# A change to a kernel

A Trainium2 kernel in raw Bass. Each change is traced through the code before it is run; then its result is given, and at the end why.

## The inputs

From the reference program:

~~~python
D_MODEL = 1024
BATCH = 1
SEQ = 512
DEPTH = 2
GRID_W = 64
CTX_LEN = 256
HEAD_DIM = 64
FOURIER_GROUPS = 4
FOURIER_GROUP_DIM = 64
FOURIER_WIDTH = FOURIER_GROUPS * FOURIER_GROUP_DIM
RET_HEADS = 4
RET_DK = 64
RET_DV = 64
RET_QK_WIDTH = RET_HEADS * RET_DK
RET_WIDTH = RET_HEADS * RET_DV
RET_CHUNK = 128
ATT_HEADS = 8
ATT_KV_HEADS = 2
ATT_GROUP = ATT_HEADS // ATT_KV_HEADS
ATT_WIDTH = ATT_HEADS * HEAD_DIM
ATT_KV_WIDTH = ATT_KV_HEADS * HEAD_DIM
WINDOW = 128
ATT_BLOCK = 128
KEY_SPAN = ATT_BLOCK + 2 * WINDOW
D_MIX = FOURIER_WIDTH + RET_WIDTH + ATT_WIDTH
D_FF = 2816
N_MOD = 9
ROPE_BASE = 10000.0
ROPE_AXIS_PAIRS = HEAD_DIM // 4
NORM_EPS = 1e-6
NEG_INF = -1e30
IN_SIZES = (FOURIER_WIDTH, RET_QK_WIDTH, RET_QK_WIDTH, RET_WIDTH, RET_WIDTH, ATT_WIDTH, ATT_KV_WIDTH, ATT_KV_WIDTH)
IN_OFFSETS = tuple(int(o) for o in np.cumsum(IN_SIZES)[:-1])
D_IN = int(sum(IN_SIZES))
kernel_name = 'hybrid_fourier_retention_swa_macaron_dit'
def setup_inputs(seed: int = 0) -> dict:
    key = jax.random.key(seed)
    ks = jax.random.split(key, 16)
    nrm = jax.random.normal
    f32 = jnp.float32
    x = nrm(ks[0], (BATCH, SEQ, D_MODEL), f32)
    c = nrm(ks[1], (BATCH, D_MODEL), f32)
    ctx = nrm(ks[2], (BATCH, CTX_LEN, D_MODEL), f32)
    c_ctx = nrm(ks[3], (D_MODEL,), f32)
    norm_w = 1.0 + 0.05 * nrm(ks[4], (DEPTH, 3, D_MODEL), f32)
    w_ada = nrm(ks[5], (DEPTH, D_MODEL, N_MOD * D_MODEL), f32) * (0.5 * D_MODEL ** -0.5)
    b_ada = 0.02 * nrm(ks[6], (DEPTH, N_MOD * D_MODEL), f32)
    ffn_w_in = nrm(ks[7], (DEPTH, 2, D_MODEL, 2 * D_FF), f32) * (D_MODEL ** -0.5)
    ffn_w_out = nrm(ks[8], (DEPTH, 2, D_FF, D_MODEL), f32) * (D_FF ** -0.5)
    w_in = nrm(ks[9], (DEPTH, D_MODEL, D_IN), f32) * (D_MODEL ** -0.5)
    w_o = nrm(ks[10], (DEPTH, D_MIX, D_MODEL), f32) * (D_MIX ** -0.5)
    base_logit = jnp.asarray(np.log(2.0 ** (5.0 + np.arange(RET_HEADS)) - 1.0).astype(np.float32))
    ret_decay = base_logit[None, None, :] + 0.1 * nrm(ks[11], (DEPTH, 2, RET_HEADS), f32)
    ret_gn_w = 1.0 + 0.05 * nrm(ks[12], (DEPTH, RET_WIDTH), f32)
    attn_sink = 0.5 * nrm(ks[13], (DEPTH, ATT_HEADS), f32)
    final_norm_w = 1.0 + 0.05 * nrm(ks[14], (D_MODEL,), f32)
    return {'x': x, 'c': c, 'ctx': ctx, 'c_ctx': c_ctx, 'norm_w': norm_w, 'w_ada': w_ada, 'b_ada': b_ada,
            'ffn_w_in': ffn_w_in, 'ffn_w_out': ffn_w_out, 'w_in': w_in, 'w_o': w_o, 'ret_decay': ret_decay,
            'ret_gn_w': ret_gn_w, 'attn_sink': attn_sink, 'final_norm_w': final_norm_w}
def setup_inputs(seed=0):
    import zlib
    import numpy as np
    out = dict(_drawn_inputs(seed))
    spreads = {}
    factors = {'ret_gn_w': 8.0, 'attn_sink': 44.893}
    for name, (base, spread) in spreads.items():
        noise = np.random.default_rng([zlib.crc32(name.encode()), seed]).standard_normal(out[name].shape)
        drawn = base * np.exp(spread * noise) if base else spread * noise
        out[name] = jnp.asarray(drawn.astype(out[name].dtype))
    for name, factor in factors.items():
        out[name] = (out[name] * factor).astype(out[name].dtype)
    return out
~~~

## The kernel

This version passes the check below. Parts that the changes do not touch are left out, as marked.

~~~python
import numpy as np
import concourse.bass as bass
from concourse import mybir
from contextlib import ExitStack
P = 128
D = 1024
KD = D // P
SEQ = 512
CTX = 256
TOK = SEQ + CTX
DEPTH = 2
DFF = 2816
# ... lines 13 to 21 left out
F_T, RQ_T, RK_T, RV_T, RG_T, AQ_T, AK_T, AV_T = 0, 2, 4, 6, 8, 10, 14, 15
# ... lines 23 to 59 left out
def transformer(nc, x, c, ctx_in, c_ctx, norm_w, w_ada, b_ada, ffn_w_in, ffn_w_out, w_in, w_o,
# ... lines 61 to 67 left out
    with ctx:
        def sem(name):
            return ctx.enter_context(nc.semaphore(name))
        sizes = dict(h=KD * TOK * 4, xhi=KD * TOK * 4, xlo=KD * TOK * 4, ahi=HALF * TOK * 4,
# ... lines 72 to 80 left out
        a0, x0, m0 = start["ahi"], start["xhi"], start["m"]
# ... lines 82 to 86 left out
        xhi = place("xhi", [P, KD, TOK], f32r, start["xhi"])
        xlo = place("xlo", [P, KD, TOK], f32r, start["xlo"])
# ... lines 89 to 91 left out
        whi = place("whi", [P, 2, HALF, P], f32r, start["whi"])
        wlo = place("wlo", [P, 2, HALF, P], f32r, start["wlo"])
        ada = [place(f"ada{q}", [P, ADA_TILES // ADA_PIECES, 2 * P], f32, at) for q, at in enumerate(
            (start["ada"], start["ada"] + 4096, start["m"] + 2 * TOK * 4, start["m"] + 2 * TOK * 4 + 4096))]
        rstd = place("rstd", [P, TOK], f32, m0)
        tnorm = place("tnorm", [P, 4, TOK], f32, m0 + TOK * 4)
        xfull = place("xfull", [P, 2, TOK], f32, m0 + 3 * TOK * 4)
        gate = place("gate", [P, TOK], f32, m0 + TOK * 4)
# ... lines 100 to 106 stand in the diff
        t0 = a0 + WIN_TILES * TOK * 4
        z = place("z", [P, WIN_TILES, TOK], f32, a0)
        dft_sb = place("dft_sb", [P, 2, SEQ // P, SEQ], f32, t0)
        rope_sb = place("rope_sb", [P, 2, SEQ], f32, m0)
        swapped = place("swapped", [P, SEQ], f32, m0 + 2 * SEQ * 4)
        pq = place("pq", [P, TOK // P, 4 * P], f32, m0)
        vret = place("vret", [P, TOK // P, 2 * P], f32, m0)
        xlo0 = start["xlo"]
        kdk = place("kdk", [P, TOK // P, RH, 2, HD], f32, xlo0 + 4 * TOK * 4)
        qd = [place(f"qd{hd}", [P, TOK], f32, x0 + k * TOK * 4) for hd, k in enumerate((2, 3, 6, 7))]
# ... lines 117 to 120 left out
        sdec = [place(f"sdec{b}", [P, 2, P], f32, t0 + at) for b, at in enumerate((0, 1024, 2048, 14336))]
        osq = place("osq", [P, 2, TOK], f32, x0 + 4 * TOK * 4)
        zt = [a0 + k * TOK * 4 for k in range(WIN_TILES)]
# ... lines 124 to 131 left out
        wfin = place("wfin", [P, D], f32, x0)
        osb = place("osb", [P, 2, D], f32, x0 + D * 4)
        junk = place("junk", [P, D], f32, x0 + 3 * D * 4)
# ... lines 135 to 141 left out
        part = sb("part", [P, 2 * P])
# ... lines 143 to 177 left out
        s_w = [sem(f"weights_ready{s}") for s in range(2)]
        s_unit = [sem(f"unit_done{s}") for s in range(2)]
        s_free = [sem(f"psum_read{s}") for s in range(2)]
# ... lines 181 to 208 left out
        s_xh = sem("xhi_ready")
        s_xn = sem("xn_ready")
# ... lines 211 to 290 left out
        def h_value(m, k):
            if m == 0:
                return 1
            i = max(i for i, ph in enumerate(phases) if ph[2] == m - 1)
# ... lines 295 to 300 left out
        def norm_parts(m):
            cut = SEQ if norm_tokens(m) == TOK else SEQ // 2
            return [(0, cut), (cut, norm_tokens(m))]
        def acc_count(m, part, n):
            base = 2 if m == 0 else (KD + 2) + (KD + 4) * (m - 1) + 2
            return base + n + 1 + (2 * part if m and n >= KD - 2 else 0)
        def sq_count(m, part, n):
            base = 0 if m == 0 else KD + (KD + 2) * (m - 1)
            return base + n + 1 + (2 * part if m and n >= KD - 2 else 0)
# ... lines 310 to 316 stand in the diff
            kind, l, m, hf = phases[i][:4]
            b, in_steps, out_steps = ADA_STEPS.get((l, m % 3 // 2, hf), (0, 0, 0))
            skip = 1 if kind == "in" and hf == 0 else 0
            count = {"in": in_steps, "out": out_steps}.get(kind, 0)
            b += 2 * (in_steps if kind == "out" else 0) - 2 * skip
            runs, at = [], 0
            if skip:
                runs, at = [(0, 1, None, l)], 1
# ... lines 325 to 357 left out
        def _(sp):
# ... lines 359 to 380 left out
            def load_unit(i, s, j, src, wait):
                if wait is not None:
                    sp.wait_ge(s_w[s], wait)
# ... lines 384 to 391 left out
            for i, (kind, l, m, hf, units, kt) in enumerate(phases):
# ... lines 393 to 401 left out
                elif kind == "out":
# ... lines 403 to 409 left out
                if kind in ("in", "out"):
                    for a, e, b, layer in ada_runs(i, units // 2):
# ... lines 412 to 429 left out
                        if kind == "in" and hf == 0 and a == 1 and b is not None:
                            load_step(1, None, layer)
                            sp.wait_ge(s_xn, xn_count(m, 1, KD - 1))
# ... lines 433 to 436 left out
                elif kind == "win":
                    for n in range(WIN_TILES):
                        if n == 4:
                            sp.wait_ge(s_xn, xn_count(m, 1, KD - 1))
# ... lines 441 to 443 left out
                        if AQ_T <= n < AK_T:
                            sp.wait_ge(s_w[n % 2], j0 + n // 2)
# ... lines 446 to 462 left out
            for s in range(2):
                sp.wait_ge(s_free[s], h_value(NS, KD - 2))
# ... lines 465 to 471 left out
        def _(pool):
# ... lines 473 to 475 left out
            def low(out, src, high):
                return nc.gpsimd.tensor_tensor(out, src, high.bitcast(f32), ALU.subtract)
            for l in range(DEPTH):
# ... lines 479 to 488 left out
                for v in range(KV_HEADS):
                    own = slice(HD * v, HD * v + HD)
                    pool.wait_ge(s_kh[l], 2 * v + 2)
                    for half in range(2):
                        low(ak_lo[v][HD * half:HD * half + HD, :], z[own, AK_T, :], ak_hi[v][own, :]
                            ).then_inc(s_kl[l], 1)
                for t in range(GROUP):
                    for v in range(KV_HEADS):
# ... lines 497 to 499 left out
                        low(st[oth, 0:tq], z[own, AQ_T + t, 0:tq], st[own, 0:tq]).then_inc(s_ql[l], 1)
        @blk.tensor
        def _(pe):
            def split_product(s, kt, i, hi, lo, t, before):
                parts = [(0, SEQ)] + ([(SEQ, TOK)] if t == TOK else [])
                last = None
                for k in range(kt):
                    if before is not None:
                        before(k)
                    for n, (w, v) in enumerate(((whi, hi), (whi, lo), (wlo, hi))):
                        for p0, p1 in parts:
                            last = nc.tensor.matmul(pg[s][:, p0:p1], w[:, s, k], v[:, k, p0:p1],
                                                    start=(k == 0 and n == 0), stop=(k == kt - 1 and n == 2))
                last.then_inc(s_unit[s], 1)
            def unit(i, s, j, hi, lo, t, before=None):
                pe.wait_ge(s_w[s], j + (pair0(i) + 1))
                pe.wait_ge(s_free[s], read_value(i, j - 1))
                split_product(s, phases[i][5], i, hi, lo, t, before)
            def ada_fold(t, i):
                pe.wait_ge(s_sum, sum_value(t, i) + ADA_TILES)
                pe.wait_ge(s_mod, i + t // 2)
                for b in range(2):
                    last = nc.tensor.matmul(pa[1][:, 2 * b:2 * b + 2], part[:, b * P:(b + 1) * P], halves,
# ... lines 523 to 526 left out
            for r, n in enumerate((MT, MT, 68)):
# ... lines 528 to 537 left out
            def first_modulation(q):
                pe.wait_ge(s_ada0[q], 32)
                if q >= 2:
                    pe.wait_ge(s_mod, 2 * (q - 1))
                for k in range(KD):
                    j = k % 4
                    last = nc.tensor.matmul(pa[q % 2][32 * j:32 * j + 32, :], cond[:, k], ada_first[q][:, k],
                                            start=(k < 4), stop=(k >= 4))
                last.then_inc(s_ada_first, 1)
            def first_fold(q):
                pe.wait_ge(s_part0[q % 2], q // 2 + 1)
                for t in range(4):
                    last = nc.tensor.matmul(pa[q % 2][:, 2 * t:2 * t + 2],
                                            part_first[:, (4 * q + t) * P:(4 * q + t + 1) * P], fold,
                                            start=True, stop=True)
                last.then_inc(s_fold0, 1)
            pe.wait_ge(s_cond, 1)
            pe.wait_ge(s_ones, 3)
            def square_sums(m, part_):
                p0, p1 = norm_parts(m)[part_]
                pe.wait_ge(s_acc, acc_count(m, part_, KD - 1))
                nc.tensor.matmul(pn[:, 512 * part_:512 * part_ + p1 - p0], ones[:, :], rstd[:, p0:p1],
                                 start=True, stop=True).then_inc(s_ss, 1)
            def part_product(s, k, kt, hi, lo, p0, p1, c0):
                for n, (w, v) in enumerate(((whi, hi), (whi, lo), (wlo, hi))):
                    last = nc.tensor.matmul(pg[s][:, c0:c0 + p1 - p0], w[:, s, k], v[:, k, p0:p1],
                                            start=(k == 0 and n == 0), stop=(k == kt - 1 and n == 2))
                return last
            def last_pair(i, hi, lo):
                m, kt, j = next_norm(i), phases[i][5], phases[i][4] // 2 - 1
                for part_, (p0, p1) in enumerate(norm_parts(m)):
                    for s in range(2):
                        if part_ == 0:
                            pe.wait_ge(s_w[s], j + pair0(i) + 1)
                            pe.wait_ge(s_free[s], read_value(i, j - 1))
                        for k in range(kt):
                            last = part_product(s, k, kt, hi, lo, p0, p1, 512 * part_)
                            if part_ == 1 and s == 0 and k == KD - 1:
                                square_sums(m, 0)
                        last.then_inc(s_unit[s] if part_ else s_early, 1)
# ... lines 578 to 590 stand in the diff
                        order = [(0, k) for k in range(half)] + [(1, k) for k in range(half)] + [
                            (s, k) for k in range(half, KD) for s in range(2)]
                    elif part_ == 0:
                        order = [(s, half * b + k) for b in range(2) for s in range(2) for k in range(half)]
                    else:
                        order = [(s, k) for s in range(2) for k in range(KD)]
                    for s, k in order:
                        if part_ == 0 and k == 0:
                            pe.wait_ge(s_w[s], pair0(i) + 1)
                            pe.wait_ge(s_free[s], read_value(i, -1))
                        if s == 0:
                            pe.wait_ge(s_xn, xn_count(m, part_, k))
                        last = part_product(s, k, KD, xhi, xlo, p0, p1, p0)
                        if k == KD - 1 and part_ == len(parts) - 1:
# ... lines 605 to 617 stand in the diff
                for s in range(2):
                    pe.wait_ge(s_free[s], read_value(i, WIN_TILES // 2 - 1))
                pe.wait_ge(s_zr[l], len(ROPE_TILES))
                for tt in range(nt):
                    if tt >= 2:
                        pe.wait_ge(s_pq[l][tt % 2], tt // 2)
                    for ft in range(2):
                        last = nc.tensor.matmul(pa[tt % 2][:, ft * 256:ft * 256 + 256],
# ... lines 626 to 658 left out
                def chunk_kv(s):
# ... lines 660 to 664 left out
                    for dr, tt in enumerate((fwd[s], bwd[s])):
# ... lines 666 to 693 left out
                def variance(p):
# ... lines 695 to 697 left out
                    for p0, p1 in [(0, SEQ)] + ([(SEQ, TOK)] if tq == TOK else []):
                        last = nc.tensor.matmul(pn[:, p0:p1], block, osq[:, p, p0:p1], start=True, stop=True)
                    last.then_inc(s_var[l], 1)
                units = att_units(l)
                def att_scores(q):
# ... lines 703 to 709 left out
                    if nk:
                        c0 = SEQ - nk * P
                        sides = ([(c0, 0)] if n > 0 else []) + ([(SEQ - P, 1)] if n < SEQ // P - 1 else [])
                        for part_, (k, first_) in enumerate(((ak_hi, True), (ak_lo, False))):
# ... lines 714 to 754 left out
                def att_values(q):
# ... lines 756 to 764 left out
                    for j, kt in enumerate(tiles):
# ... lines 766 to 776 left out
                    if q + 2 < len(units):
                        att_scores(q + 2)
                    if q < len(units):
                        att_transpose(q)
                    if 1 <= q <= len(units):
                        att_values(q - 1)
            for i, (kind, l, m, hf, units, kt) in enumerate(phases):
                t = tokens(i)
# ... lines 785 to 791 stand in the diff
                        with pe.Fori(a, e) as f:
                            unit(i, 0, f, xhi, xlo, t)
                            unit(i, 1, f, xhi, xlo, t)
                            if b is not None:
                                ada_fold(b, f)
                elif kind == "out":
                    n = units // 2 - (next_norm(i) is not None)
                    for a, e, b, _ in ada_runs(i, n):
# ... lines 800 to 806 left out
                elif kind == "win":
                    first_pair(i, win_tokens(l, 0))
# ... lines 809 to 815 left out
                    for b, e, tw in runs:
                        if tw == TOK:
                            pe.wait_ge(s_xn, xn_count(m, 1, KD - 1))
                        with pe.Fori(b, e) as j:
                            unit(i, 0, j, xhi, xlo, tw)
                            unit(i, 1, j, xhi, xlo, tw)
                    mix(i, l)
                else:
                    pe.wait_ge(s_y[l], y_count(l))
                    with pe.Fori(0, units // 2 - 1) as j:
                        unit(i, 0, j, xhi, xlo, t)
                        unit(i, 1, j, xhi, xlo, t)
                    last_pair(i, xhi, xlo)
            for s in range(2):
                pe.wait_ge(s_free[s], h_value(NS, KD - 2))
# ... lines 831 to 835 left out
        def _(act):
# ... lines 837 to 841 left out
            def split_hi(i, s, j, after=None):
                act.wait_ge(s_raw[s], raw_value(i, j))
                if i or not isinstance(j, int) or j:
                    act.wait_ge(s_unit[s], j + pair0(i))
                nk = phases[i][5]
                nc.scalar.copy(whi[:, s, 0:nk], raw[:, s, 0:nk]).then_inc(s_whi[s], 1)
            def square(m, k, s, value):
                t = norm_tokens(m)
                col = slice(k, k + 1) if isinstance(k, int) else ds(k, 1)
                act.wait_ge(s_free[s], value)
# ... lines 852 to 854 left out
            def square_part(i, part_, s):
                m = next_norm(i)
                p0, p1 = norm_parts(m)[part_]
                if part_ == 0:
                    act.wait_ge(s_h0, 2 * (m - 1) + s + 1)
                    act.wait_ge(s_acc, acc_count(m, 0, KD - 4 + s))
                else:
                    act.wait_ge(s_free[s], read_value(i, phases[i][4] // 2 - 1))
                nc.scalar.activation(xfull[:, s, p0:p1], h[:, KD - 2 + s, p0:p1], ACT.Square).then_inc(s_sq, 1)
# ... lines 864 to 872 left out
            for tt in range(0, TOK // P, 2):
                act.wait_ge(s_xT, tt + 1)
                nc.scalar.copy(h[:, :, tt * P:(tt + 1) * P], pg[0][:, :].rearrange("p (k t) -> p k t", k=KD)
                               ).then_inc(s_xTr[0] if tt < 4 else s_free[0], 1)
            split_hi(0, 0, 0)
            split_hi(0, 1, 0)
            act.wait_ge(s_free[1], 1)
            for k in range(KD):
                square(0, k, k % 2, 1)
            def copy_first(q):
                act.wait_ge(s_ada_first, q + 1)
                nc.scalar.copy(part_first[:, q * 512:(q + 1) * 512], pa[0]).then_inc(s_part0[0], 1)
            copy_first(0)
            def decays():
                act.wait_ge(s_lgd, 1)
                link(nc.scalar.activation(lgt[:, 1], lgt[:, 0], ACT.Exp, scale=-1.0))
                nc.scalar.activation(lgt[:, 2], lgt[:, 1], ACT.Ln, bias=1.0).then_inc(s_lg, 1)
            def norm(i, m):
                def root(part_):
                    p0, p1 = norm_parts(m)[part_]
                    act.wait_ge(s_ss, 2 * m + part_ + 1)
                    link(nc.scalar.activation(rstd[:, p0:p1], pn[:, 512 * part_:512 * part_ + p1 - p0], ACT.Ln,
                                              bias=eps[:, :], scale=1.0 / D))
                    nc.scalar.activation(rstd[:, p0:p1], rstd[:, p0:p1], ACT.Exp, scale=-0.5).then_inc(s_r, 1)
                def shift_hi(part_, k):
                    p0, p1 = norm_parts(m)[part_]
                    v = 1 if p0 >= SEQ else 0
                    act.wait_ge(s_t, xn_count(m, part_, k))
                    nc.scalar.activation(xhi[:, k, p0:p1], tnorm[:, k % 4, p0:p1], ACT.Identity,
                                         bias=mod[:, shift + k, v:v + 1]).then_inc(s_xh, 1)
# ... lines 903 to 927 stand in the diff
                def query_copies(hd):
                    b = hd % 2
                    for half in range(2):
                        last = nc.scalar.copy(qd[hd][HD * half:HD * half + HD, 0:tq],
                                              z[HD * b:HD * b + HD, RQ_T + hd // 2, 0:tq])
                    last.then_inc(s_qc[l], 1)
                def att_keys_hi():
                    for v in range(KV_HEADS):
# ... lines 936 to 949 left out
                act.wait_ge(s_unit[1], pair0(i) + WIN_TILES // 2)
# ... lines 951 to 966 left out
                for ft in range(2):
                    act.wait_ge(s_f2[l], ft + 1)
                    nc.scalar.copy(xhi[:, ft, 0:tq], (pn, pg[0])[ft][:, 0:tq]).then_inc(s_yhi[l], 1)
# ... lines 970 to 981 left out
                for q in range(len(units) + 4):
# ... lines 983 to 1003 left out
                    if q >= 4 and q % 2 == 0:
# ... lines 1005 to 1007 left out
                        nc.scalar.copy(xhi[:, 4 + t, n * P:(n + 1) * P], pa[pr % 2][:, P:2 * P]).then_inc(s_yhi[l], 1)
# ... lines 1009 to 1014 left out
            for i, (kind, l, m, hf, units, kt) in enumerate(phases):
# ... lines 1016 to 1020 left out
                if kind == "in":
                    def step(f, nxt, jn, b):
                        act.wait_ge(s_unit[0], f + (j0 + 1))
# ... lines 1024 to 1028 left out
                        nc.scalar.activation(gate[:, 0:t], pg[0][:, 0:t], ACT.Silu).then_inc(s_free[0], 1)
                        split_hi(nxt, 0, jn)
                        split_hi(nxt, 1, jn)
# ... lines 1032 to 1040 left out
                elif kind in ("out", "wo"):
                    def step(j, nxt, jn, b):
                        for s in range(2):
                            if nxt < len(phases):
                                split_hi(nxt, s, jn)
# ... lines 1046 to 1052 left out
                    else:
                        square_part(i, 0, 0)
                        square_part(i, 0, 1)
                else:
                    for n in range(WIN_TILES):
                        s, tw = n % 2, win_tokens(l, n)
                        act.wait_ge(s_unit[s], j0 + n // 2 + 1)
                        if RG_T <= n < AQ_T:
                            nc.scalar.activation(z[:, n, 0:tw], pg[s][:, 0:tw], ACT.Silu).then_inc(s_free[s], 1)
                        else:
                            scaled = RK_T <= n < RV_T or AQ_T <= n < AK_T
                            nc.scalar.mul(z[:, n, 0:tw], pg[s][:, 0:tw], HD ** -0.5 if scaled else 1.0
# ... lines 1065 to 1070 stand in the diff
                act.wait_ge(s_fT, tt + 1)
                b = slice(tt, tt + 1)
                link(nc.scalar.activation(junk[:, :], pfin[tt][:, :], ACT.Square, accum_out=fstat[:, b]))
                link(nc.scalar.activation(fstat[:, b], fstat[:, b], ACT.Ln, bias=eps[:, :], scale=1.0 / D))
                nc.scalar.activation(fstat[:, b], fstat[:, b], ACT.Exp, scale=-0.5).then_inc(s_fs, 1)
        @blk.vector
        def _(dve):
            chain = [0]
            def mark(ins):
# ... lines 1080 to 1084 left out
            def split_lo(i, s, j):
                dve.wait_ge(s_whi[s], j + (pair0(i) + 1))
                nk = phases[i][5]
                nc.vector.tensor_sub(wlo[:, s, 0:nk], raw[:, s, 0:nk], whi[:, s, 0:nk].bitcast(f32)
                                     ).then_inc(s_w[s], 1)
# ... lines 1090 to 1104 left out
            for tt in range(1, TOK // P, 2):
                dve.wait_ge(s_xT, tt + 1)
                nc.vector.tensor_copy(h[:, :, tt * P:(tt + 1) * P], pg[1][:, :].rearrange("p (k t) -> p k t", k=KD)
                                      ).then_inc(s_xTr[1] if tt < 4 else s_free[1], 1)
            for k in range(KD):
                sum_squares(0, k, k % 2)
            split_lo(0, 0, 0)
            split_lo(0, 1, 0)
            def copy_first(q):
                dve.wait_ge(s_ada_first, q + 1)
                nc.vector.tensor_copy(part_first[:, q * 512:(q + 1) * 512], pa[1]).then_inc(s_part0[1], 1)
            def read_first(q):
                dve.wait_ge(s_fold0, q + 1)
                for g in range(2):
                    c = slice(g * KD + 2 * q, g * KD + 2 * q + 2)
                    nc.vector.tensor_tensor(mod[:, c], pa[q % 2][:, 4 * g:4 * g + 4].rearrange("p (t v) -> p t v", v=2),
                                            bias[:, c].unsqueeze(2).broadcast_to([P, 2, 2]), ALU.add
                                            ).then_inc(s_mod, 1)
                dve.wait_ge(s_mod, 2 * q + 2)
                k = slice(2 * q, 2 * q + 2)
# ... lines 1125 to 1134 stand in the diff
                link(nc.vector.tensor_scalar(nlg[:, :], lgt[:, 0], 0.0, None, ALU.is_equal))
                link(nc.vector.tensor_tensor(lgt[:, 0], lgt[:, 0], nlg[:, :], ALU.add))
                link(nc.vector.tensor_tensor(lgt[:, 2], lgt[:, 2], nlg[:, :], ALU.add))
                link(nc.vector.reciprocal(lgt[:, 0], lgt[:, 0]))
                link(nc.vector.tensor_tensor(lgt[:, 2], lgt[:, 2], lgt[:, 0], ALU.mult))
                link(nc.vector.tensor_tensor(lgt[:, 2], lgt[:, 2], lgt[:, 1], ALU.mult))
                link(nc.vector.scalar_tensor_tensor(lg[:, :], lg[:, :], 0.0, lgt[:, 2], ALU.min, ALU.subtract))
                link(nc.vector.tensor_scalar(nlg[:, :], lg[:, :], -1.0, None, ALU.mult))
                for l in range(DEPTH):
                    for dr in range(2):
                        own, b = slice(HD * dr, HD * dr + HD), (2 * l + dr) * RH
                        link(nc.vector.tensor_copy(lgq[own, l], lg[own, b:b + RH]))
            def sum_ada(t, i, q):
                dve.wait_ge(s_ada[q], i * 32 + (16 * (t - ADA_FIRST) + 32))
                for a in range(ADA_TILES // ADA_PIECES):
                    n = q * (ADA_TILES // ADA_PIECES) + a
                    if n == 0:
                        dve.wait_ge(s_fold, i + (t - ADA_FIRST) // 2)
                        ins = nc.vector.tensor_scalar(part[:, :], ada[q][:, a], cond2[:, 0:1], None, ALU.mult)
                    else:
                        dve.wait_ge(s_sum, sum_value(t, i) + n)
                        ins = nc.vector.scalar_tensor_tensor(part[:, :], ada[q][:, a], cond2[:, n:n + 1], part[:, :],
# ... lines 1157 to 1174 left out
            def add_part(i, part_, s):
                m = next_norm(i)
                p0, p1 = norm_parts(m)[part_]
                n, v = KD - 2 + s, 1 if p0 >= SEQ else 0
                if part_:
                    dve.wait_ge(s_unit[s], pair0(i) + phases[i][4] // 2)
                else:
                    dve.wait_ge(s_early, 2 * (m - 1) + s + 1)
                nc.vector.scalar_tensor_tensor(h[:, n, p0:p1], pg[s][:, 512 * part_:512 * part_ + p1 - p0],
                                               gcol[:, n, v:v + 1], h[:, n, p0:p1], ALU.mult, ALU.add
                                               ).then_inc(s_free[s] if part_ else s_h0, 1)
            def sum_part(m, part_, s):
                p0, p1 = norm_parts(m)[part_]
                dve.wait_ge(s_sq, sq_count(m, part_, KD - 2 + s))
                dve.wait_ge(s_acc, acc_count(m, part_, KD - 2 + s) - 1)
                nc.vector.tensor_tensor(rstd[:, p0:p1], rstd[:, p0:p1], xfull[:, s, p0:p1], ALU.add
                                        ).then_inc(s_acc, 1)
            def norm(i, m):
                shift = m // 3 * MT + m % 3 * 3 * KD
                def scaled(part_, k):
                    p0, p1 = norm_parts(m)[part_]
                    v = 1 if p0 >= SEQ else 0
                    dve.wait_ge(s_r, 2 * m + part_ + 1)
                    dve.wait_ge(s_coef, coef_count(m, k))
                    if k >= 4:
                        dve.wait_ge(s_xn, xn_count(m, part_, k - 4))
                    nc.vector.scalar_tensor_tensor(tnorm[:, k % 4, p0:p1], h[:, k, p0:p1], acol[:, k, v:v + 1],
                                                   rstd[:, p0:p1], ALU.mult, ALU.mult).then_inc(s_t, 1)
                def low(part_, k):
                    p0, p1 = norm_parts(m)[part_]
                    v = 1 if p0 >= SEQ else 0
                    dve.wait_ge(s_xh, xn_count(m, part_, k))
# ... lines 1207 to 1232 stand in the diff
                for k in range(KD):
# ... lines 1234 to 1241 stand in the diff
                col = slice(n, n + 1) if isinstance(n, int) else ds(n, 1)
                for v, (p0, p1) in enumerate([(0, SEQ)] + ([(SEQ, TOK)] if t == TOK else [])):
                    hv = h[:, col, p0:p1].rearrange("p o t -> p (o t)")
                    last = nc.vector.scalar_tensor_tensor(hv, pg[s][:, p0:p1], gcol[:, col, v:v + 1].rearrange(
                        "p o v -> p (o v)"), hv, ALU.mult, ALU.add)
                last.then_inc(s_free[s], 1)
            def y_low(l, k, src, p0, p1, hi_count):
                dve.wait_ge(s_yhi[l], hi_count)
                nc.vector.tensor_sub(xlo[:, k, p0:p1], src, xhi[:, k, p0:p1].bitcast(f32)).then_inc(s_y[l], 1)
            def mix(i, l):
# ... lines 1252 to 1316 left out
                def ret_post(p, stage):
# ... lines 1318 to 1321 left out
                    elif stage == 1:
                        link(nc.vector.scalar_tensor_tensor(o, o, vecs[:, 64 + 2 * l + p:65 + 2 * l + p],
                                                            z[:, RG_T + p, 0:tq], ALU.mult, ALU.mult))
                    elif stage == 2:
                        link(nc.vector.tensor_copy(xhi[:, 2 + p, 0:tq], o))
                    else:
                        nc.vector.tensor_sub(xlo[:, 2 + p, 0:tq], o, xhi[:, 2 + p, 0:tq].bitcast(f32)
# ... lines 1329 to 1347 left out
                for q in range(-1, len(units) + 3):
# ... lines 1349 to 1376 left out
                    if pr is not None:
                        dve.wait_ge(s_av[l], 2 * pr + 2)
                        dve.wait_ge(s_dv, rden_done)
                        nc.vector.tensor_tensor(otok[:, pr % 2].rearrange("p (s f) -> p s f", s=2),
                                                pa[pr % 2][:, 0:P].rearrange("p (s f) -> p s f", s=2),
                                                rden[:, p].unsqueeze(2).broadcast_to([P, 2, HD]), ALU.mult
                                                ).then_inc(s_o[l], 1)
                    if q >= 4 and q % 2 == 0:
# ... lines 1385 to 1393 stand in the diff
                j0 = pair0(i)
                more = i + 1 < len(phases)
                if kind in ("in", "win") and hf == 0:
                    norm(i - 1, m)
                if kind == "in":
                    def step(f, nxt, jn, b):
                        if b is not None:
                            sum_ada(b, f, 0)
                            sum_ada(b, f, 1)
                        split_lo(nxt, 0, jn)
# ... lines 1404 to 1406 left out
                        dve.wait_ge(s_unit[1], f + (j0 + 1))
                        dve.wait_ge(s_free[0], read_value(i, f))
# ... lines 1409 to 1411 left out
                        nc.vector.tensor_tensor(gate[:, 0:t], gate[:, 0:t], pg[1][:, 0:t], ALU.mult
                                                ).then_inc(s_free[1], 1)
                        dve.wait_ge(s_free[1], read_value(i, f))
# ... lines 1415 to 1417 left out
                        split_lo(nxt, 1, jn)
# ... lines 1419 to 1429 left out
                elif kind in ("out", "wo"):
# ... lines 1431 to 1435 left out
                    for a, e, b, _ in ada_runs(i, units // 2 - 1):
                        with dve.Fori(a, e) as j:
                            for s in range(2):
# ... lines 1439 to 1442 left out
                                split_lo(i, s, j + 1)
# ... lines 1444 to 1447 left out
                    if nn is None:
                        for s in range(2):
                            add_branch(i, s, units // 2 - 1, units - 2 + s)
                            if more:
                                split_lo(i + 1, s, 0)
                    else:
                        coefficients(nn)
                        for s in range(2):
                            add_part(i, 0, s)
                            sum_part(nn, 0, s)
                        add_part(i, 1, 0)
                else:
                    for n in range(WIN_TILES):
                        s = n % 2
                        if n in ROPE_TILES:
                            dve.wait_ge(s_free[s], read_value(i, n // 2))
                            if n == ROPE_TILES[0]:
                                dve.wait_ge(s_rope[l], 16)
                            else:
                                dve.wait_ge(s_zr[l], ROPE_TILES.index(n))
                            zn = z[:, n, 0:SEQ]
                            link(nc.vector.stream_shuffle(swapped[:, :], zn, [(a + 16) % 32 for a in range(32)]))
                            link(nc.vector.tensor_tensor(zn, zn, rope_sb[:, 0], ALU.mult))
                            link(nc.vector.tensor_tensor(swapped[:, :], swapped[:, :], rope_sb[:, 1], ALU.mult))
# ... lines 1472 to 1477 stand in the diff
                dve.wait_ge(s_fs, tt + 1)
                if tt >= 2:
                    dve.wait_ge(s_out[tt % 2], 16)
                nc.vector.scalar_tensor_tensor(osb[:, tt % 2], pfin[tt][:, :], fstat[:, tt:tt + 1],
                                               wfin[:, :], ALU.mult, ALU.mult).then_inc(s_fo, 1)
INPUTS = ['x', 'c', 'ctx', 'c_ctx', 'norm_w', 'w_ada', 'b_ada', 'ffn_w_in', 'ffn_w_out', 'w_in', 'w_o',
          'ret_decay', 'ret_gn_w', 'attn_sink', 'final_norm_w']
def kernel(**inputs):
# ... lines 1486 to 1498 left out
~~~

## The check

Each version is built for the chip and then run in the instruction-level simulator with its race detector on. The run must end, and the outputs must be finite and agree with the reference within bounds. A version can fail by a data race, a semaphore race, a deadlock, NaN or inf, wrong values, a read of memory that it has not written, or a refusal by the build. The simulator fills memory that was never written with NaN and refuses most reads of bytes that still belong to an earlier tile.

## Change 1, to the kernel above

~~~diff
--- before.py
+++ after.py
@@ -100,7 +100,7 @@
         xtok = place("xtok", [P, TOK // P, D], f32, start["alo"])
         chunk_bytes = KD * 4 * P * 4
         ada_first = [place(f"ada_first{q}", [P, KD, 4 * P], f32, at) for q, at in enumerate(
-            (x0, x0 + chunk_bytes, a0, a0 + chunk_bytes))]
+            (x0, start["xlo"] + chunk_bytes // 2, a0, a0 + chunk_bytes))]
         part_first = place("part_first", [P, ADA_FIRST * P], f32, start["alo"] + TOK // P * D * 4)
         rows = place("rows", [P, 3, P], f32, m0)
         window_sb = place("window_sb", [P, 2 * P], f32, m0 + TOK * 4)
@@ -310,7 +310,7 @@
         def coef_count(m, k):
             return k // 2 + 1 if m == 0 else KD // 2 + m
         def xn_count(m, part, k):
-            return KD * (2 * m + part) + k + 1
+            return 2 * k + part + 1 if m == 0 else KD * (2 * m + part) + k + 1
         def win_tokens(l, n):
             return TOK if l < DEPTH - 1 or n in (4, 5, 6, 7, 14, 15) else SEQ
         def ada_runs(i, n):
@@ -578,13 +578,6 @@
             def first_pair(i, t):
                 m = phases[i][2]
                 parts = norm_parts(m) if t == norm_tokens(m) else norm_parts(m)[0:1]
-                if m == 0:
-                    first_modulation(0)
-                    first_modulation(1)
-                    square_sums(m, 0)
-                    first_fold(0)
-                    first_fold(1)
-                    first_modulation(2)
                 for part_, (p0, p1) in enumerate(parts):
                     half = KD // 2
                     if part_ < len(parts) - 1:
@@ -605,13 +598,30 @@
                             last.then_inc(s_unit[s], 1)
                         if part_ == 0 and (s, k) == (0, 1):
                             square_sums(m, 1)
-                        if m == 0 and part_ == 0:
-                            if (s, k) == (0, 1):
-                                first_fold(2)
-                            if (s, k) == (0, 3):
-                                first_modulation(3)
-                            if (s, k) == (1, 1):
-                                first_fold(3)
+            def opening_pair(i):
+                first_modulation(0)
+                square_sums(0, 0)
+                square_sums(0, 1)
+                first_fold(0)
+                first_modulation(1)
+                for s in range(2):
+                    pe.wait_ge(s_w[s], 1)
+                    pe.wait_ge(s_free[s], 1)
+                for k in range(KD - 2):
+                    for part_, (p0, p1) in enumerate(norm_parts(0)):
+                        pe.wait_ge(s_xn, xn_count(0, part_, k))
+                        for s in range(2):
+                            part_product(s, k, KD, xhi, xlo, p0, p1, p0)
+                    if k % 2 == 0:
+                        first_fold(k // 2 + 1)
+                    elif k // 2 + 2 < 4:
+                        first_modulation(k // 2 + 2)
+                for s in range(2):
+                    for k in range(KD - 2, KD):
+                        for part_, (p0, p1) in enumerate(norm_parts(0)):
+                            pe.wait_ge(s_xn, xn_count(0, part_, k))
+                            last = part_product(s, k, KD, xhi, xlo, p0, p1, p0)
+                    last.then_inc(s_unit[s], 1)
             def mix(i, l):
                 nt = TOK // P if l < DEPTH - 1 else SEQ // P
                 tq = nt * P
@@ -785,7 +795,10 @@
                 if kind == "in":
                     for a, e, b, _ in ada_runs(i, units // 2):
                         if hf == 0 and a == 0:
-                            first_pair(i, t)
+                            if i == 0:
+                                opening_pair(i)
+                            else:
+                                first_pair(i, t)
                             a = 1
                             if a == e:
                                 continue
@@ -903,25 +916,26 @@
                 shift = m // 3 * MT + m % 3 * 3 * KD
                 nc.scalar.preload_act_table_set("natural_log_exp_and_others")
                 root(0)
-                if m:
-                    split_hi(i + 1, 0, 0)
+                if m == 0:
+                    root(1)
+                    for k in range(KD):
+                        if k == 4:
+                            copy_first(2)
+                        shift_hi(0, k)
+                        shift_hi(1, k)
+                    return
+                split_hi(i + 1, 0, 0)
                 shift_hi(0, 0)
-                if m:
-                    square_part(i, 1, 0)
+                square_part(i, 1, 0)
                 shift_hi(0, 1)
-                if m:
-                    split_hi(i + 1, 1, 0)
-                    square_part(i, 1, 1)
+                split_hi(i + 1, 1, 0)
+                square_part(i, 1, 1)
                 for k in range(2, KD):
-                    if m == 0 and k == 2:
-                        copy_first(2)
                     shift_hi(0, k)
                     if k == 5:
                         root(1)
                 for k in range(KD):
                     shift_hi(1, k)
-                if m == 0:
-                    decays()
             def mix(i, l):
                 nt = TOK // P if l < DEPTH - 1 else SEQ // P
                 tq = nt * P
@@ -1065,6 +1079,8 @@
                                           ).then_inc(s_free[s], 1)
                         nxt, jn = (i, n // 2 + 1) if n + 2 < WIN_TILES else (i + 1, 0)
                         split_hi(nxt, s, jn)
+                        if l == 0 and n == 1:
+                            decays()
                     mix(i, l)
             nc.scalar.preload_act_table_set("natural_log_exp_and_others")
             for tt in range(SEQ // P):
@@ -1125,10 +1141,11 @@
                 nc.vector.scalar_tensor_tensor(acol[:, k], mod[:, KD + 2 * q:KD + 2 * q + 2], 1.0,
                                                vecs[:, k].unsqueeze(2).broadcast_to([P, 2, 2]),
                                                ALU.add, ALU.mult).then_inc(s_coef, 1)
-            def decays():
+            def decay_logits():
                 dve.wait_ge(s_vec, 16 * 3)
                 link(nc.vector.tensor_scalar(lgt[:, 1], lg[:, :], -1.0, None, ALU.mult))
                 nc.vector.tensor_tensor(lgt[:, 0], lg[:, :], lgt[:, 1], ALU.max).then_inc(s_lgd, 1)
+            def decays():
                 dve.wait_ge(s_lg, 1)
                 dve.wait_ge(s_lgd, 1)
                 link(nc.vector.tensor_scalar(lgt[:, 0], lgt[:, 1], 1.0, -1.0, ALU.add, ALU.add))
@@ -1207,26 +1224,34 @@
                     nc.vector.scalar_tensor_tensor(xlo[:, k, p0:p1], tnorm[:, k % 4, p0:p1],
                                                    mod[:, shift + k, v:v + 1], xhi[:, k, p0:p1].bitcast(f32),
                                                    ALU.add, ALU.subtract).then_inc(s_xn, 1)
+                if m == 0:
+                    for q in range(4):
+                        if q == 3:
+                            copy_first(3)
+                        read_first(q)
+                        scaled(0, 2 * q)
+                        scaled(1, 2 * q)
+                        low(0, 2 * q)
+                        scaled(0, 2 * q + 1)
+                        low(1, 2 * q)
+                        scaled(1, 2 * q + 1)
+                        if q == 0:
+                            copy_first(1)
+                        low(0, 2 * q + 1)
+                        low(1, 2 * q + 1)
+                    return
                 scaled(0, 0)
                 scaled(0, 1)
                 low(0, 0)
-                if m:
-                    split_lo(i + 1, 0, 0)
+                split_lo(i + 1, 0, 0)
                 scaled(0, 2)
                 low(0, 1)
-                if m:
-                    sum_part(m, 1, 0)
-                    add_part(i, 1, 1)
-                    split_lo(i + 1, 1, 0)
-                    sum_part(m, 1, 1)
+                sum_part(m, 1, 0)
+                add_part(i, 1, 1)
+                split_lo(i + 1, 1, 0)
+                sum_part(m, 1, 1)
                 for k in range(2, KD):
                     if k + 1 < KD:
-                        if m == 0 and k == 3:
-                            read_first(2)
-                        if m == 0 and k == 4:
-                            copy_first(3)
-                        if m == 0 and k == 5:
-                            read_first(3)
                         scaled(0, k + 1)
                     low(0, k)
                 scaled(1, 0)
@@ -1234,8 +1259,8 @@
                     if k + 1 < KD:
                         scaled(1, k + 1)
                     low(1, k)
-                if m == 0:
-                    decays()
+                if m == 1:
+                    decay_logits()
             def add_branch(i, s, j, n):
                 dve.wait_ge(s_unit[s], j + (pair0(i) + 1))
                 t = tokens(i)
@@ -1385,9 +1410,6 @@
                         out = (q - 4) // 2
                         n, t, _ = units[2 * out]
                         y_low(l, 4 + t, pa[out % 2][:, P:2 * P], n * P, (n + 1) * P, 3 + out)
-            copy_first(1)
-            read_first(0)
-            read_first(1)
             dve.wait_ge(s_cond, 5)
             for i, (kind, l, m, hf, units, kt) in enumerate(phases):
                 t = tokens(i)
@@ -1472,6 +1494,8 @@
                             nc.vector.tensor_tensor(zn, zn, swapped[:, :], ALU.add).then_inc(s_zr[l], 1)
                         nxt, jn = (i, n // 2 + 1) if n + 2 < WIN_TILES else (i + 1, 0)
                         split_lo(nxt, s, jn)
+                        if l == 0 and n == 6:
+                            decays()
                     mix(i, l)
             dve.wait_ge(s_wf, 16)
             for tt in range(SEQ // P):
~~~

### Trace

**1. Hunks in order.**
- `ada_first[1]` moves from `x0 + chunk_bytes` to `start["xlo"] + chunk_bytes // 2`.
- `xn_count` for m = 0 becomes `2 * k + part + 1`; it numbers s_t, s_xh and s_xn.
- `first_pair` loses its m = 0 code. `opening_pair` is new: PE, banks pa[0], pa[1], pn, pg[0], pg[1], semaphores s_ada_first, s_fold0, s_ss, s_unit.
- The phase loop calls `opening_pair` for i = 0.
- ACT `norm`: m = 0 gets its own order, with `copy_first(2)` at k = 4.
- ACT `decays` moves to win, l = 0, n = 1.
- DVE `decays` splits; `decay_logits` runs at the end of norm 1, `decays` at win n = 6.
- DVE `norm`: m = 0 gets a loop over q with `read_first`, `copy_first(1)` and `copy_first(3)`.
- The calls before `dve.wait_ge(s_cond, 5)` go.

**2. The moved buffer.** `chunk_bytes` is 8·4·128·4 = 16384. xlo is 8·768·4 = 24576 bytes, so `ada_first[1]` fills xlo bytes 8192 to 24576 and ends exactly at its end. Slot k of xlo starts at 3072k: k = 0 and 1 end at 6144, and k = 2 covers 6144 to 9216, so part 1 of k = 2 is the first overlap. Can DVE write it before PE has read? `low(1, 2)` lies in q = 1, after `copy_first(1)`, whose `dve.wait_ge(s_ada_first, q + 1)` waits for 2, the last matmul of `first_modulation(1)`. Matmuls finish in order by the Trainium skill's TensorE page, so those reads are over.

`ada_first[0]` covers xhi bytes 0 to 16384. `shift_hi(0, 0)` writes xhi k = 0 on ACT. ACT itself passed `copy_first(0)`, which waits for s_ada_first 1. This is ordered as well. Chunks 2 and 3 stay in ahi and are read before `s_unit[0]` rises. The left-out placements could hold another early tenant of xlo; none is printed.

**3. Count order for m = 0.** DVE issues scaled (0,0), (1,0), (0,1), (1,1) in q = 0, so s_t goes 1, 2, 3, 4. ACT runs `shift_hi(0, k)` then `shift_hi(1, k)`: waits 1, 2, 3, 4. DVE lows come as (0,0), (1,0), (0,1), (1,1). For q = 3 the same pattern gives 13 to 16. `xn_count(0, 1, 7)` = 14 + 1 + 1 = 16, equal to the old 8 + 7 + 1, so SP's wait before the second part of the ada load still means every `low` is done. Each of the three semaphores has one incrementing engine.

**4. tnorm slots.** Does `scaled(0, 4)` overwrite slot 0 too soon? It waits s_xn ≥ `xn_count(0, 0, 0)` = 1, the low of (0,0), which itself waited on s_xh for ACT's read. `scaled(1, 4)` waits 2. Slots 2 and 3 share bytes with xfull. Those squares were consumed before s_acc 10, which precedes s_ss, s_r and any scaled.

**5. Deadlock walk.** PE: modulation 0, square sums 0 and 1 (both s_acc ≥ 2 + 7 + 1 = 10), fold 0 after ACT's copy 0, modulation 1. ACT: root 0 and root 1 on s_ss 1 and 2. pn banks 0 and 1 are separate, and root 0 writes only `rstd[:, 0:512]` while square sum 1 reads 512:768.
- q = 0: `read_first(0)` needs s_fold0 1, present. `copy_first(1)` needs modulation 1, which does not wait on DVE because q < 2.
- PE k = 0 needs xn 1 and 2; `low(1, 0)` comes before `copy_first(1)`. Then fold 1 needs s_part0[1] ≥ 1, given.
- PE k = 1 needs xn 3 and 4, both of q = 0. `first_modulation(2)` needs s_mod 2, from `read_first(0)`.
- q = 1: s_fold0 2, then xn to 8. ACT finishes k = 3, then `copy_first(2)` on s_ada_first 3.
- PE k = 2 needs 5 and 6; fold 2 needs s_part0[0] ≥ 2. Then q = 2 reads it and gives xn 9 to 12.
- PE k = 3 needs 7 and 8; `first_modulation(3)` needs s_mod 4. `copy_first(3)` needs s_ada_first 4, reached without q = 3.
- PE k = 4 needs 9 and 10, then fold 3 with s_part0[1] ≥ 2. `read_first(3)` then passes.
- PE k = 5 needs 12; the tail needs 16.
No wait looks ahead of its producer.

**6. pa banks.** Modulation 2 rewrites pa[0] after s_mod 2, so `read_first(0)` has finished; fold 2 follows the copy through s_part0. Modulation 3 in pa[1] waits s_mod 4. Each pass between PE and a reader has its semaphore, so no two engines meet in a bank, the error the Trainium skill's PSUM page describes.

**7. Accumulation.** In `part_product`, start is set only at k = 0, n = 0. For each s the parts go to columns 0:512 and 512:768, which are different 2 KiB banks if pg starts on a bank, as the 512-column output split needs. k runs 0 to 5 for both s, then 6 and 7 per s: each group gets all eight k and one start. `last` is part 1, k = 7, and later matmuls end later, so s_unit is sound. The literal `s_free[s] >= 1` matches the transposes' last reads (tt = 4 and 5), the only s_free increments so far, and `h_value(0, ...)` = 1.

**8. mod, acol.** `low` and `shift_hi` read mod columns 2q and 2q + 1. `read_first(q)` writes them, waits s_mod 2q + 2, and raises s_coef to q + 1, as `coef_count(0, k)` = k // 2 + 1 demands. ACT gets this through s_t. The waits that cover bias and vecs stand in left-out lines that still run earlier on DVE.

**9. s_cond 5.** This wait now precedes `copy_first(1)`. Could its producer depend on that copy? The increments are left out. ACT's printed work up to norm depends on nothing from DVE's read_first, so no cycle appears.

**10. Decays.** `decay_logits` ends DVE's norm 1; ACT waits s_lgd at n = 1, after that norm; DVE waits s_lg at n = 6. ACT reaches n = 1 without DVE's n = 6, so no cycle. The last consumers matter: lg, nlg and lgq are now ready only at n = 6. ACT's mix has `act.wait_ge(s_unit[1], pair0(i) + WIN_TILES // 2)`. Unit 15 needs the weights split at n = 13, issued by DVE after the linked decays, so anything behind that wait sees them. Readers on Pool or elsewhere in the left-out lines cannot be seen; the printed Pool wait is on the keys of mix. The overwriting of lgt is ordered by s_lg.

**11. Weighing.** Every printed wait of the new order is met, no bank is shared unsafely, and totals of the semaphores are unchanged. The riskiest new access is the DVE write of xlo from k = 2 over `ada_first[1]`, closed by `dve.wait_ge(s_ada_first, q + 1)` in `copy_first(1)`. The remaining risk is a hidden early reader of the decays, or a hidden early tenant of xlo. A pass is forecast.

Verdict before the run: it passes the check (chance of passing: 82 in 100).

### Result

The version passed the check. It also gave the right result on a Trainium2 chip.

## Why change 1 passed

A near version failed with a data race:

~~~text
RaceCondition: Single-core race (core 0)
WRITE(xlo_51) without proper synchronization with prior op READ(ada_first1_67) which is PE instruction #70, but this WRITE is only synchronized with PE instructions through #65.
Prior Instruction I-1279 :  PE Matmult out=[dt.float32@p67_set+512:[[1024, 32], [1, 512]]] in=[dt.float32@ada_first1_67_set+2048:[[4096, 128], [1, 512]], dt.float32@cond_set+128:[[256, 128], [1, 32]]] start_tensor_calc=False stop_tensor_calc=True tile_size=(128, 32) tile_position=(0, 0) 
[cut]
~~~

From that version to this one:

~~~diff
--- before.py
+++ after.py
@@ -101,5 +101,5 @@
         chunk_bytes = KD * 4 * P * 4
         ada_first = [place(f"ada_first{q}", [P, KD, 4 * P], f32, at) for q, at in enumerate(
-            (x0, x0 + chunk_bytes, a0, a0 + chunk_bytes))]
+            (x0, start["xlo"] + chunk_bytes // 2, a0, a0 + chunk_bytes))]
         part_first = place("part_first", [P, ADA_FIRST * P], f32, start["alo"] + TOK // P * D * 4)
         rows = place("rows", [P, 3, P], f32, m0)
~~~

The easiest place to break is the start of the first norm. DVE's q = 0 trip now issues `low(0, 2 * q)` and `low(1, 2 * q)` before `copy_first(1)`, whose `dve.wait_ge(s_ada_first, q + 1)` is what tells DVE that PE has finished reading `ada_first[1]`. In the kernel before the change, `copy_first(1)` stood ahead of the whole norm.

The near version kept `x0 + chunk_bytes`. That buffer spans bytes 16384 to 32768 from x0, while xhi holds only 24576, so with xlo placed likely right behind, its last 8192 bytes lie in xlo. The message names `WRITE(xlo_51)` against the PE read of `ada_first1_67` at element offset 2048, which is k = 4: byte 16384 + 8192 = 24576, the first byte of xlo. The write is likely `low(0, 0)`, into xlo bytes 0 to 2048.

The placement `start["xlo"] + chunk_bytes // 2` starts at byte 8192 of xlo. Before the wait only k = 0 is written, up to byte 3072. The first overlapping write, `low(1, 2)`, comes in q = 1, after the wait for `s_ada_first` 2.

The rule comes from the message: a write over bytes PE still reads must be synchronized with that read.

The trace in hindsight. The forecast was right. Step 2 decided it: it placed the buffer at xlo bytes 8192 to 24576, found part 1 of k = 2 as the first overlap, and closed it with the wait in `copy_first(1)`. Step 2 on other early tenants of xlo, step 8 on the bias and vecs waits, step 9 on the producer of s_cond 5 and step 10 on readers of the decays rested on left-out lines. The pass shows that none of these made the simulated run fail; the right result on a chip is a separate observation of one version.

To carry over. When a wait that ends a staging buffer's life is moved behind the first writes of a tensor sharing its memory, compute the byte ranges of the writes issued before that wait and check that the buffer starts beyond them, including any spill past the tensor it was placed in.
